# A change to a kernel

A Trainium2 kernel in raw Bass. Each change is traced through the code before it is run; then its result is given, and at the end why.

## The inputs

From the reference program:

~~~python
D_MODEL = 1024
BATCH = 1
SEQ = 512
DEPTH = 1
PLE_DIM = 256
MIX_WIDTH = D_MODEL
ATTN_WIDTH = MIX_WIDTH // 2
SGU_WIDTH = MIX_WIDTH - ATTN_WIDTH
HEAD_DIM = 64
N_ATTN_HEADS = ATTN_WIDTH // HEAD_DIM
N_SGU_GROUPS = 4
SGU_GROUP_DIM = SGU_WIDTH // N_SGU_GROUPS
SGU_CHUNK = 128
DILATION_PAIRS = ((128, 1), (512, 4), (2048, 16))
QBLK = 128
D_FF = ((8 * D_MODEL + 3 * 256 - 1) // (3 * 256)) * 256
PROJ_COLS = 3 * ATTN_WIDTH + 2 * SGU_WIDTH
EPS = 1e-6
NEG = -1e30
DEPTH_2 = 2
N_MIXERS = 2
N_A_LAYERS = (DEPTH_2 + 1) // 2
N_B_LAYERS = DEPTH_2 // 2
Q_BLOCK = 128
SB_HEADS = 16
SB_HEAD_DIM = D_MODEL // SB_HEADS
DSA_HEADS = 16
DSA_LATENT = 128
DSA_V_DIM = D_MODEL // DSA_HEADS
IDX_HEADS = 8
IDX_DIM = 64
TOPK_MAX = 256
DSA_IN = DSA_HEADS * DSA_LATENT + DSA_LATENT + IDX_HEADS * IDX_DIM + IDX_DIM + IDX_HEADS
NUM_BUCKETS = 32
MAX_DISTANCE = 128
FFN_DIM = 2816
CONV_W = 3
RMS_EPS = 1e-6
NEG_2 = -1e30
_drawn_inputs = setup_inputs
def setup_inputs(seed=0):
    out = dict(first_inputs(seed))
    for name, value in second_inputs(seed + 1).items():
        if name != "x":
            out[name + "_2"] = value
    return out
def setup_inputs(seed=0):
    import zlib
    import numpy as np
    out = dict(_drawn_inputs(seed))
    spreads = {}
    factors = {'sgu_ln_g': 3.478,
     'sgu_ln_b': 6.822,
     'b_pe_gate': 8.0,
     'ada_b_2': 6.372,
     'norm_mix_2': 6.356,
     'norm_ffn_2': 4.896,
     'dsa_q_norm_2': 8.0,
     'dsa_k_norm_2': 8.0,
     'rel_bias_2': 5.067,
     'ffn_conv_b_2': 8.0}
    for name, (base, spread) in spreads.items():
        noise = np.random.default_rng([zlib.crc32(name.encode()), seed]).standard_normal(out[name].shape)
        drawn = base * np.exp(spread * noise) if base else spread * noise
        out[name] = __import__('jax').numpy.asarray(drawn.astype(out[name].dtype))
    for name, factor in factors.items():
        out[name] = (out[name] * factor).astype(out[name].dtype)
    return out
~~~

## The kernel

This version passes the check below. Parts that the changes do not touch are left out, as marked.

~~~python
from contextlib import ExitStack
import math
import numpy as np
import concourse.bass as bass
from concourse import mybir
F32 = mybir.dt.float32
F32R = mybir.dt.float32r
BF16 = mybir.dt.bfloat16
U32 = mybir.dt.uint32
ACT = mybir.ActivationFunctionType
ALU = mybir.AluOpType
P = 128
S = 512
D = 1024
DC = D // P
TT = S // P
# ... lines 17 to 23 left out
D_HEADS, D_LAT, D_V = 16, 128, 64
IDX_HEADS, IDX_DIM = 8, 64
# ... lines 26 to 34 left out
MOD = 6 * DC
# ... lines 36 to 91 left out
    before = 0
# ... lines 93 to 109 left out
def two_blocks(nc, x_in, p_in, vecs_in, stream_in, ada_in, consts_in, bias_in, onehot_in, rel_in,
               sgu_g_in, sgu_b_in, bs_in, ws_in, c_in, scratch, out):
    ctx = ExitStack()
    def sb(name, shape, dt=F32, stack=None):
        return (stack or ctx).enter_context(nc.sbuf_tensor(name, shape, dt))
    def sem(name):
        return ctx.enter_context(nc.semaphore(name))
    with ctx:
        x = sb("x", [P, DC, S])
        a_hi = sb("a_hi", [P, DC, S], F32R)
# ... lines 120 to 123 left out
        big = sb("big", [P, 24, S])
        tmp = sb("tmp", [P, 4, S])
        with ExitStack() as first:
            y = sb("y", [P, DC, S], F32, first)
            bias = sb("bias", [P, DC, S], F32, first)
        with ExitStack() as second:
            soft = sb("soft", [P, 2 * DC, S], F32, second)
            ctx.push(second.pop_all())
# ... lines 132 to 144 left out
        n_stat = 2 * D_HEADS * TT
        neg_max = sb("neg_max", [P, n_stat])
        den = sb("den", [P, n_stat])
        rden = sb("rden", [P, n_stat])
# ... lines 149 to 158 left out
        with ExitStack() as second:
            probs_t = sb("probs_t", [P, 4, S], F32, second)
            ctx.push(second.pop_all())
        with ExitStack() as first:
            cond = sb("cond", [P, D], F32, first)
        with ExitStack() as second:
            k_lat = sb("k_lat", [P, S], F32, second)
            not_selected = sb("not_selected", [P, TT, S], BF16, second)
# ... lines 167 to 175 stand in the diff
        ones = consts[:, 1, :]
        upper = consts[:, 2, :]
        causal = consts[:, 3, :]
        strict = consts[:, 4, :]
        q_rms = squares[:, 0, 0:5 * D_HEADS * TT].rearrange("p (k n) -> p k n", k=5)
# ... lines 181 to 199 left out
        masks_ready, table_ready = sem("masks_ready"), sem("table_ready")
# ... lines 201 to 205 left out
        scaled_ready, hi_ready, lo_ready, lo_pool_ready = sem("scaled_ready"), sem("hi_ready"), sem("lo_ready"), sem("lo_pool_ready")
# ... lines 207 to 224 left out
        dq_done, q_squared, q_summed, q_scaled, q_scaled_late, q_turned, q_placed, q_placed_late = (
            sem(n) for n in ("dq_done", "q_squared", "q_summed", "q_scaled", "q_scaled_late", "q_turned", "q_placed", "q_placed_late"))
# ... lines 227 to 244 left out
        def low_done(name, c):
            mine = POOL_LOWS.get(name, ())
            if c in mine:
                return lo_pool_ready, POOL_AT[name] + mine.index(c) + 1
            return lo_ready, LOW_AT[name] + sum(k not in mine for k in range(c)) + 1
# ... lines 250 to 258 left out
        def pe_tile(pe, name, j, i, first_bank=0, norm=None):
            s = (START[name] + j) % SPLIT
            pe.wait_ge(split_ready, START[name] + 1 + i)
            counter, value = freed(name, i - 3)
            pe.wait_ge(counter, value)
# ... lines 264 to 271 left out
        def pe_tile_pair(pe, name, j, chunks, high, low, start=True, stop=True, after=None):
# ... lines 273 to 424 left out
        def pe_token_tiles(pe, name, halves=1, split=None, between=None, first_half=0):
            if name != "v" and not first_half:
                pe_begin(pe, name)
            for h in range(first_half, halves):
                for b in range(4):
# ... lines 430 to 433 left out
                    for t, k2 in ([(t, k2) for k2 in range(2) for t in range(TT)] if first else
# ... lines 435 to 444 left out
                        if split and h == t == 0:
                            pe.wait_ge(*low_done(split, k))
# ... lines 447 to 481 left out
        def pe_down(pe, name, n, norm=None):
            def chunk(j, i, start=False):
# ... lines 484 to 487 left out
                for c in (4, 5, 6, 7, 0, 1, 2, 3) if start else range(DC):
                    if start and c == 0:
                        pe_begin(pe, {"down1": "pe_proj", "down2": "qi", "down3": "end"}[name])
                    m = pe_three_passes(pe, bank[c][:], w_hi[:, s, c * P:(c + 1) * P], w_lo[:, s, c * P:(c + 1) * P],
                                        hi, lo, start, False, skip_group_check=True)
# ... lines 493 to 503 left out
            for c in range(DC):
                for i in last:
                    s, j = (START[name] + i) % SPLIT, i % 4
                    m = pe_three_passes(pe, bank[c][:], w_hi[:, s, c * P:(c + 1) * P], w_lo[:, s, c * P:(c + 1) * P],
                                        a_hi[:, j, :], a_lo[:, j, :], False, i == FC - 1, skip_group_check=True)
# ... lines 509 to 512 left out
                if norm and c == DC - 1:
                    pe_sum_group(pe, norm, 0)
        def attention(name, heads):
            sems = {k: sem(f"{name}_{k}") for k in
                    ("scores", "scaled", "masked", "exp", "rden", "normed", "turned", "copied", "copied_fourth", "out", "evac")}
# ... lines 518 to 524 stand in the diff
        def table_buf(n):
            return (square_sum[:, 0, :], square_sum[:, 1, :], squares[:, 1, :], first_rows[:])[n % 4]
        def d_table(h, cols):
            return (y if h < 8 else bias)[:, h % 8, cols - 1::-1]
        index_rows = squares[IDX_DIM:IDX_DIM + IDX_HEADS, 1, :]
        lat_sums = bank[7][:, 0:TT]
        q_sums = squares[:, 0, 5 * D_HEADS * TT:6 * D_HEADS * TT]
        def q_columns(g):
            return slice(4 * TT * g, 4 * TT * (g + 1))
        def q_tokens(g, t):
            return big[:, 4 * (g + 1) + t, :] if g < 3 else probs_t[:, t, :]
        def index_buf(n):
            return probs_t[:, n % 4, :] if n % 8 < 4 else big[:, 12 + n % 4, :]
        def out_bank(h):
            return bank[6 + (h // 2) % 2]
# ... lines 540 to 553 left out
        def a_weights(u):
            return (tmp[:, u % 4, :], y[:, 4 + u % 4, :], big[:, 4 + u % 4, :])[u // 4 % 3]
# ... lines 556 to 561 left out
        def a_copied(u):
            fourths = (u + 1) // 4 - 1
            if u < A_TURNED:
                return a_sems["copied"], u + 1
            return (a_sems["copied_fourth"], fourths) if u % 4 == 3 else (a_sems["copied"], u + 1 - fourths)
        def pe_scores(pe, first):
            for u in (first, first + 1):
                h, i = a_units[u]
                cols = P * (i + 1)
                pe.matmul(a_scores(u)[:, 0:cols], big[half(h), h // 2, i * P:(i + 1) * P],
                          big[half(h), 16 + h // 2, 0:cols], start=True, stop=True).then_inc(a_sems["scores"], 1)
        def pe_turn(pe, u):
            pe.wait_ge(a_sems["normed"], u + 1)
# ... lines 575 to 578 left out
            m.then_inc(a_sems["turned"], 1)
        def pe_first_units(pe, p):
            if p == 3:
                pe_spread(pe, "sgu")
            if p in A_SCORED_AT:
# ... lines 584 to 590 left out
                else:
                    pe.wait_ge(a_sems["normed"], first - 2)
                pe_scores(pe, first)
            if p == 13:
                pe.wait_ge(a_sems["normed"], 10)
# ... lines 596 to 600 left out
        def pe_pairs(pe):
            n = len(a_units)
            pe.wait_ge(a_sems["normed"], A_FIRST)
            for step in range(A_FIRST, n + A_TURN + 2):
# ... lines 605 to 609 left out
                if step + 2 < n and step % 2 == 0:
# ... lines 611 to 613 left out
                    else:
                        pe.wait_ge(a_sems["masked"], step)
# ... lines 616 to 627 left out
        def pe_outputs(pe, u):
            sems, units = a_sems, a_units
# ... lines 630 to 632 left out
            if h >= 4 and i == 0:
                pe.wait_ge(sems["evac"], h // 2 - 1)
            for j in range(i + 1):
                for side in range(2):
# ... lines 637 to 639 left out
                    if j == i:
                        m.then_inc(sems["out"], 1)
        def dve_mask(v, u):
            h, i = a_units[u]
            cols = P * (i + 1)
            v.wait_ge(a_sems["scores"], u + 1)
            if u >= A_FIRST:
                v.wait_ge(a_sems["turned"], u - A_FIRST + 1)
            v.tensor_tensor_reduce(a_weights(u)[:, 0:cols], a_scores(u)[:, 0:cols], bias[:, h, S - cols:S],
                                   -1.0, 3e38, ALU.add, ALU.min, neg_max[:, u:u + 1]).then_inc(a_sems["masked"], 1)
        def dve_norm(v, u):
            cols = P * (a_units[u][1] + 1)
            v.wait_ge(a_sems["exp"], u + 1)
            v.reciprocal(rden[:, u:u + 1], den[:, u:u + 1]).then_inc(a_sems["rden"], 1)
            v.wait_ge(a_sems["rden"], u + 1)
            v.tensor_scalar(a_weights(u)[:, 0:cols], a_exps(u)[:, 0:cols], rden[:, u:u + 1], None,
                            ALU.mult).then_inc(a_sems["normed"], 1)
        def dve_pairs(v):
# ... lines 658 to 673 left out
            for step in range(A_FIRST, n + A_TURN):
# ... lines 675 to 678 left out
                if step - 1 in A_GATING:
                    c = A_GATING.index(step - 1)
                    v.wait_ge(hi_ready, SPLIT_AT["sgu"] + c + 1)
                    v.tensor_tensor(a_lo[:, 4 + c, :], gating(c), f32(a_hi[:, 4 + c, :]), ALU.subtract).then_inc(lo_ready, 1)
                for u in a_turns(step):
                    if u % 4 == 3:
                        cols = P * (a_units[u][1] + 1)
                        v.wait_ge(a_sems["turned"], u + 1)
                        v.wait_ge(a_sems["out"], u - 3)
                        v.tensor_copy(y[:, u % 4, 0:cols], a_turned(u)[:, 0:cols]).then_inc(a_sems["copied_fourth"], 1)
        def act_exp(a, u):
            cols = P * (a_units[u][1] + 1)
            a.wait_ge(a_sems["masked"], u + 1)
            a.activation(a_exps(u)[:, 0:cols], a_weights(u)[:, 0:cols], ACT.Exp, bias=neg_max[:, u:u + 1],
                         scale=-1.0, accum_out=den[:, u:u + 1]).then_inc(a_sems["exp"], 1)
        def act_copy(a, u):
            cols = P * (a_units[u][1] + 1)
            a.wait_ge(a_sems["turned"], u + 1)
            if u >= 4:
                a.wait_ge(a_sems["out"], u - 3)
            a.activation(y[:, u % 4, 0:cols], a_turned(u)[:, 0:cols], ACT.Copy).then_inc(a_sems["copied"], 1)
# ... lines 700 to 704 left out
        def act_pairs(a):
            n = len(a_units)
            def evacuate(c):
                a.wait_ge(a_sems["out"], 8 * c + 8)
                a.activation(big[:, c, :], bank[6 + c % 2][:], ACT.Copy).then_inc(a_sems["evac"], 1)
            for step in range(A_FIRST, n + A_TURN):
                if step < n:
                    act_exp(a, step)
                if step in A_GATING:
                    c = A_GATING.index(step)
                    a.wait_ge(scaled_ready, T_AT["sgu"] + c + 1)
                    a.activation(a_hi[:, 4 + c, :], gating(c), ACT.Copy).then_inc(hi_ready, 1)
                for u in a_turns(step):
                    if u % 4 != 3:
                        act_copy(a, u)
# ... lines 720 to 809 stand in the diff
        B_PAIRS, B_UNITS = B_HEADS // 2, 5
        B_DENSE, B_WEIGHTS = (0, 1), 8
        B_EARLY = 6
        def b_out_bank(c):
            return bank[1 if c < B_PAIRS - 1 else 6]
        def b_place(side, j):
            return ((3 + side, 0), (side, 0), (2, 256 * side), (side, 384))[j]
        def b_bank(side, j):
            return bank[(2 + side, 4 + side, 6 + side, 4 + side)[j]], (0, 0, 0, 384)[j]
        def b_logits(u):
            return last_banks[:, :, 0:256] if u == 2 else bank[(4, 5, None, 2, 3)[u]][:]
        def b_unit(t, u):
            return t[:, u, :].rearrange("p (n s) -> p n s", n=2) if u == 2 else t[:, u, :]
        def b_values(h, j):
            return (tmp, probs_t)[h // 8][:, j, 64 * (h % 8):64 * (h % 8) + 64]
# ... lines 825 to 832 left out
        def pe_stick(pe):
            def logits(c, side, j, first):
                o, at = b_bank(side, j)
                rows = slice(64 * side, 64 * side + 64)
                i = TT - 1 - j
                pe.matmul(o[:, at:at + S - P * j], big[rows, c, i * P:(i + 1) * P], big[rows, 16 + c, 0:S - P * j],
                          start=first, stop=True, skip_group_check=True)
            def mask(side, j):
                o, at = b_bank(side, j)
                own = at + P * (TT - 1 - j)
                return pe.matmul(o[:, own:own + P], strict_b[:], ident_b[:], start=False, stop=True, skip_group_check=True)
            def logits_of_early_queries(c):
# ... lines 845 to 851 left out
                for side in range(2):
                    mask(side, 1)
                    mask(side, 3).then_inc(b_z, 1)
                mask(0, 2)
                mask(1, 2).then_inc(b_z, 1)
            def copied(c):
                pe.wait_ge(b_copied_act, 3 * c)
                pe.wait_ge(b_copied_dve, 2 * c)
            def logits_of_last_queries(c):
# ... lines 861 to 863 left out
                for side in range(2):
                    mask(side, 0).then_inc(b_z, 1)
            def turn(c):
                pe.wait_ge(b_weights, B_UNITS * (c + 1))
                for u in range(B_UNITS):
                    for side in range(2):
                        for j in range(TT):
                            if b_place(side, j)[0] != u:
                                continue
                            o, at = b_bank(side, j)
# ... lines 874 to 877 left out
            def outputs(c):
                copied(c + 1)
                pe.wait_ge(*freed("bqk", 2 * min(c + 2, B_PAIRS)))
                for j in range(TT):
                    for side in range(2):
                        u, at = b_place(side, j)
# ... lines 884 to 921 left out
        def dve_stick(v):
            def left(c, u):
                v.wait_ge(b_keep, B_UNITS * c + u + 1)
                for side in range(2):
                    for j in range(TT):
                        if b_place(side, j)[0] == u:
                            o, at = b_bank(side, j)
                            width = S - P * j
                            keys = o[:, at:at + width][:, ::-1]
# ... lines 931 to 962 left out
        def dve_low_of_bank(v, name, c, b):
            v.wait_ge(*high_done(name, c))
            v.tensor_tensor(a_lo[:, c, :], b[:], f32(a_hi[:, c, :]), ALU.subtract).then_inc(lo_ready, 1)
        def act_stick(a):
# ... lines 967 to 971 left out
            def evacuate(c):
                a.wait_ge(b_out, c + 1)
                if c < B_EARLY:
                    a.activation(big[:, c, :], b_out_bank(c)[:], ACT.Copy).then_inc(b_evac, 1)
                else:
                    a.activation(a_hi[:, c, :], b_out_bank(c)[:], ACT.Copy).then_inc(hi_ready, 1)
# ... lines 978 to 1137 left out
        def dve_diag(v, name, add=True, wait=True):
# ... lines 1139 to 1201 left out
        def act_split_hidden(a, name):
            for t in range(1, FC):
# ... lines 1204 to 1216 left out
                a.activation(a_hi[:, t % 4, :], big[:, t, :], ACT.Copy).then_inc(hi_ready, 1)
        def dve_split_hidden(v, name):
            for t in range(1, FC):
                v.wait_ge(hi_ready, SPLIT_AT[name] + t + 1)
# ... lines 1221 to 1251 left out
        def _(pool):
# ... lines 1253 to 1276 left out
            for n, (high, low) in enumerate(((half_high, half_ready), (high_ready, split_ready))):
# ... lines 1278 to 1280 left out
                pool.tensor_tensor(w_lo[:, 0, part], raw[:, 0, part], f32(w_hi[:, 0, part]), ALU.subtract).then_inc(low, 1)
# ... lines 1282 to 1300 left out
                    scale_queries(pool, g, t).then_inc(q_scaled, 1)
            split_stream(begun, START["out3"] + 3)
            pool.wait_ge(q_scaled_late, TT)
            pool.wait_ge(tables_landed, 32)
            pool.wait_ge(selected, TT)
# ... lines 1306 to 1312 stand in the diff
            split_stream(START["out3"] + 4, N_BLOCKS)
        @block.tensor
        def _(pe):
            pe.wait_ge(zeroed, 1)
            for _ in range(HOLDS):
                pe.matmul(bank[5][:, 0:P], strict_b[:], strict_b[:], start=True, stop=True, skip_group_check=True)
# ... lines 1319 to 1323 left out
            for n in range(2):
                m = pe.matmul(bank[6 + n][0:D_HEADS, 0:SPAN // 2], big_flat[0:BUCKETS + 1, 20 * S + SPAN:20 * S + SPAN + D_HEADS],
# ... lines 1326 to 1355 left out
            pe.wait_ge(*low_done("p", 1))
# ... lines 1357 to 1382 left out
            def index_scores(first):
# ... lines 1384 to 1389 left out
                for n in (first, first + 1):
                    i, h = 1 + n // IDX_HEADS, n % IDX_HEADS
                    cols = P * (i + 1)
                    pe.matmul(bank[(4, 6)[n % 2]][:, 0:cols], big[half(h), 16 + h // 2, i * P:(i + 1) * P],
                              tmp[half(h), 2 + h % 2, 0:cols], start=True, stop=True).then_inc(index_ready, 1)
# ... lines 1395 to 1411 left out
            def turn_queries(g):
                if g == 0:
                    pe.wait_ge(relu_ready, 3 * IDX_HEADS)
                else:
                    pe.wait_ge(q_placed, 4 * g)
                for t in range(TT):
                    pe.wait_ge(*((q_scaled, 4 * g + t + 1) if g < 3 else (q_scaled_late, t + 1)))
                    for h in range(4):
                        m = pe.transpose(bank[(5, 7, 4, 6)[h]][:, t * P:(t + 1) * P], q_tokens(g, t)[:, h * P:(h + 1) * P], ident)
# ... lines 1421 to 1425 left out
            for t in range(TT):
                m = pe.transpose(bank[4][:, t * IDX_HEADS:(t + 1) * IDX_HEADS], index_rows[:, t * P:(t + 1) * P],
                                 ident[IDX_DIM:IDX_DIM + IDX_HEADS, IDX_DIM:IDX_DIM + IDX_HEADS])
            m.then_inc(wi_ready, 1)
            for i in range(D_HEADS):
                dq_block(i // 4, i % 4)
                if i == 0:
                    pe.wait_ge(lat_squared, 1)
                    for t in range(TT):
                        m = pe.matmul(lat_sums[:, t:t + 1], tmp[:, 0, t * P:(t + 1) * P], ones[:, 0:1],
                                      start=t == 0, stop=True, skip_group_check=True)
# ... lines 1437 to 1440 left out
                if i in (8, 12, 14):
                    if i == 8:
                        pe.wait_ge(k_scaled, 1)
                    turn_queries((8, 12, 14).index(i))
# ... lines 1445 to 1450 left out
                    m = pe_three_passes(pe, bank[t][:], lat_hi[:, t * P:(t + 1) * P], lat_lo[:, t * P:(t + 1) * P],
                                        w_hi[:, s, h * S:(h + 1) * S], w_lo[:, s, h * S:(h + 1) * S], True, True)
                    if h == 0 or t < 3:
                        m.then_inc(uv_ready, 1)
            m.then_inc(block_done, 1)
# ... lines 1456 to 1467 stand in the diff
            pe_tiles(pe, "gu3", done=4)
            pe_down(pe, "down3", 2)
        def act_tile(a, name, n, b, dst, func=ACT.Copy, **kw):
            a.wait_ge(block_done, b + 1)
            a.activation(dst, bank[n % 4][:], func, **kw).then_inc(banks_free["act"], 1)
        def act_token_tile(a, name, h, t, dst, func=ACT.Copy, **kw):
# ... lines 1474 to 1480 left out
        def act_conv(a, layer):
            phase = "gu2" if layer == 0 else "gu3"
            a.preload_act_table(ACT.Silu)
            def turn(r, split=False):
                for jj in range(2):
                    a.wait_ge(hidden_ready, layer * FC + jj + 1 + 2 * r)
                    for g in range(2):
# ... lines 1488 to 1490 left out
                        a.activation(tmp[:, n, :], bank[n][:], ACT.Identity, bias=vecs[:, bass.ds(r * 16 + (col + 3), 1)],
                                     scale=vecs[:, bass.ds(r * 16 + (col + 2), 1)]).then_inc(conv_base, 1)
                    counter, value = freed(phase, 2 * jj + 1)
                    a.wait_ge(counter, value + 4 * r)
                    a.activation(tmp[:, 2 * jj, :], tmp[:, 2 * jj, :], ACT.Silu).then_inc(silu_ready, 1)
# ... lines 1496 to 1505 left out
        def act_stream_squares(a, name, n, tile_ready, done):
            for c in range(DC):
# ... lines 1508 to 1510 left out
                a.activation(y[:, c, :], b, ACT.Copy).then_inc(done, 1)
        @block.scalar
        def _(a):
# ... lines 1514 to 1518 left out
            for c in range(DC + 1):
                if c < DC:
                    a.wait_ge(x_landed[c * X_PARTS // DC], 16)
                    a.activation(a_hi[:, c, :], x[:, c, :], ACT.Copy, scale=vec("ln_pre_mix", c)).then_inc(hi_ready, 1)
# ... lines 1523 to 1526 left out
            a.dma_start(big[0:BUCKETS, 20:22, :].rearrange("p c s -> p (c s)")[:, SPAN:SPAN + D_HEADS], rel_in).then_inc(onehot_landed, 16)
# ... lines 1528 to 1533 left out
            a.dma_start(bias[:], bias_in).then_inc(bias_landed, 16)
# ... lines 1535 to 1540 left out
            a.activation(first_rows[:], rstd_bank[:], ACT.Copy).then_inc(first_spread, 1)
            a.wait_ge(rel_row, 1)
            for n in range(2):
                a.activation(y_flat[0:D_HEADS, n * (SPAN // 2):(n + 1) * (SPAN // 2)], bank[6 + n][0:D_HEADS, 0:SPAN // 2],
                             ACT.Copy).then_inc(rel_copied, 1)
            a.wait_ge(rel_copied, 2)
            a.dma_start(scratch, y_flat[0:D_HEADS, 0:SPAN]).then_inc(rel_stored, 16)
# ... lines 1548 to 1653 left out
            a.activation(index_rows, bank[0][IDX_DIM:IDX_DIM + IDX_HEADS, :], ACT.Copy).then_inc(wi_rows, 1)
            a.activation(tmp[64:P, 3, :], bank[0][0:64, :], ACT.Copy).then_inc(banks_free["act"], 1)
# ... lines 1656 to 1661 left out
            def token_copies(g):
                for t in range(TT):
# ... lines 1664 to 1667 left out
                    a.activation(q_tokens(g, t), bank[t][:], ACT.Copy).then_inc(banks_free["act"], 1)
            def token_squares(g, t):
# ... lines 1670 to 1672 left out
                for h in range(4):
                    n = 4 * TT * g + 4 * t + h
                    m = a.activation(tmp[:, t % 2, h * P:(h + 1) * P], q_tokens(g, t)[:, h * P:(h + 1) * P], ACT.Square,
                                     accum_out=q_sums[:, n:n + 1])
# ... lines 1677 to 1680 left out
            def place_queries(g, heads=range(4)):
                for h in heads:
                    a.wait_ge(q_turned, 4 * g + h + 1)
                    a.activation(big[:, 4 * g + h, :], bank[(5, 7, 4, 6)[h]][:], ACT.Copy).then_inc(q_placed, 1)
            a.wait_ge(block_done, START["lat"] + 1)
            a.activation(tmp[:, 0, :], bank[3][:], ACT.Square).then_inc(lat_squared, 1)
            a.activation(lat_hi[:], bank[3][:], ACT.Copy).then_inc(lat_split, 1)
            a.activation(k_lat[:], bank[3][:], ACT.Copy).then_inc(banks_free["act"], 1)
            a.wait_ge(wi_ready, 1)
            a.activation(wi[:].rearrange("p t h -> p (t h)"), bank[4][:, 0:TT * IDX_HEADS], ACT.Copy,
                         scale=IDX_HEADS ** -0.5).then_inc(wi_taken, 1)
# ... lines 1692 to 1722 left out
            for h in range(2):
                if h:
                    q_root(3)
                    a.preload_act_table(ACT.Exp)
                for t in range(TT):
                    if h == 0 or t < 3:
                        a.wait_ge(uv_ready, 4 * h + t + 1)
# ... lines 1730 to 1739 stand in the diff
        def dve_ada(v, m, column, factors=None):
            w = y_flat[:, m * D:(m + 1) * D]
            v.tensor_tensor_reduce(w, w, cond[:] if factors is None else factors, 1.0, 0.0, ALU.mult, ALU.add, column).then_inc(ada_done, 1)
        def dve_ada_column(v, n):
            v.wait_ge(ada_landed[n % 4], 16 * (n // 4 + 1))
            dve_ada(v, n % 4, mods[:, n:n + 1])
        def dve_conv(v, layer):
            phase = "gu2" if layer == 0 else "gu3"
            def turn(r, split=False):
                for jj in range(2):
                    for g in range(2):
# ... lines 1751 to 1753 left out
                        v.scalar_tensor_tensor(tmp[:, n, 1:S], bank[n][:, 0:S - 1], vecs[:, bass.ds(r * 16 + (col + 1), 1)],
                                               tmp[:, n, 1:S], ALU.mult, ALU.add).then_inc(conv_step, 1)
                        v.wait_ge(conv_step, layer * 2 * FC + n + 1 + 4 * r)
                        v.scalar_tensor_tensor(tmp[:, n, 2:S], bank[n][:, 0:S - 2], vecs[:, bass.ds(r * 16 + col, 1)],
                                               tmp[:, n, 2:S], ALU.mult, ALU.add).then_inc(banks_free["dve"], 1)
                    counter, value = freed(phase, 2 * jj + 2)
                    v.wait_ge(counter, value + 4 * r)
                    v.wait_ge(silu_ready, FC + layer * FC + jj + 1 + 2 * r)
                    v.tensor_tensor(big[:, bass.ds(r * 2 + jj, 1), :].rearrange("p o s -> p (o s)"), tmp[:, 2 * jj, :],
                                    tmp[:, 2 * jj + 1, :], ALU.mult).then_inc(hidden_ready, 1)
# ... lines 1764 to 1768 left out
        def dve_residual(v, update, layer, which, ready, norm=None):
            for c in range(DC):
                ready(c)
                v.scalar_tensor_tensor(x[:, c, :], bank[c][:], mod(layer, which, c), x[:, c, :], ALU.mult,
                                       ALU.add).then_inc(x_ready, 1)
# ... lines 1774 to 1777 left out
        def dve_residual_halves(v, update, layer, which):
            def add_tile(c, o, cols):
                v.scalar_tensor_tensor(x[:, c, cols], o, mod(layer, which, c), x[:, c, cols], ALU.mult, ALU.add).then_inc(x_ready, 1)
# ... lines 1781 to 1791 left out
        def dve_halved_norm(v, name, gain, shift, whole_tile, late_tiles):
            group = square_sum[:, GROUP_AT[name] % 2, :]
            def add_piece(p):
# ... lines 1795 to 1802 left out
                v.tensor_tensor(dst, half_sum[:, cols], squares[:, added % 2, cols], ALU.add).then_inc(sq_added, 1)
# ... lines 1804 to 1808 left out
            def scale(h, c):
# ... lines 1810 to 1813 left out
            def low(h, c):
                v.wait_ge(hi_ready, SPLIT_AT[name] + DC * h + c + 1)
                v.scalar_tensor_tensor(a_lo[:, c, tokens_of(h)], scaled_half(c), shift(c), f32(a_hi[:, c, tokens_of(h)]), ALU.add,
                                       ALU.subtract).then_inc(lo_ready, 1)
# ... lines 1818 to 1850 left out
        def _(v):
# ... lines 1852 to 2012 left out
            for n in range(4):
                layer, which = n // 2, (1, 4)[n % 2]
                name = ("norm_mix_2", "norm_ffn_2")[n % 2]
                at = layer * MOD + which * DC
                v.scalar_tensor_tensor(gains[:, n, :], mods[:, at:at + DC], 1.0, vec(name, layer * DC, DC), ALU.add,
                                       ALU.mult).then_inc(mods_ready, 1)
            def gate(o, p, c, tiles, cols):
# ... lines 2020 to 2022 left out
                v.tensor_tensor(x[:, c:c + tiles, cols], x[:, c:c + tiles, cols], o, ALU.add).then_inc(x_ready, tiles)
# ... lines 2024 to 2034 left out
            v.wait_ge(*low_done("mix1", DC - 2))
            v.wait_ge(*low_done("mix1", DC - 1))
# ... lines 2037 to 2041 left out
            def index_add(n):
# ... lines 2043 to 2050 left out
                v.scalar_tensor_tensor(big[:, 20 + i, 0:cols], index_buf(n)[:, 0:cols], wi[:, i, h:h + 1], big[:, 20 + i, 0:cols],
                                       ALU.mult, ALU.add).then_inc(index_added, 1)
            def top_round(n):
                i, turn = 1 + n // (TOPK // 8), n % (TOPK // 8)
                cols = P * (i + 1)
                scores = big[:, 20 + i, 0:cols]
# ... lines 2057 to 2060 left out
                v.max(top8[:], scores).then_inc(top_step, 1)
                v.wait_ge(top_step, 2 * n + 1)
                v.match_replace(scores, top8[:], scores, TAKEN).then_inc(top_step, 1)
                if turn == TOPK // 8 - 1:
                    v.wait_ge(top_step, 2 * n + 2)
                    v.tensor_scalar(not_selected[:, i, 0:cols], scores, TAKEN, NEG, ALU.not_equal, ALU.mult).then_inc(selected, 1)
# ... lines 2067 to 2072 left out
            v.tensor_tensor(lat_lo[:], k_lat[:], f32(lat_hi[:]), ALU.subtract).then_inc(lat_split, 1)
            v.wait_ge(k_rstd_ready, 1)
            v.scalar_tensor_tensor(k_lat[:], k_lat[:], kq_gain[:, 0:1], rstd_bank[:], ALU.mult, ALU.mult).then_inc(k_scaled, 1)
# ... lines 2076 to 2089 left out
            for t in range(2, TT):
                v.wait_ge(*freed("dq", 4 * 3 + t + 1))
                for h in range(4):
                    n = 4 * TT * 3 + 4 * t + h
                    q = q_tokens(3, t)[:, h * P:(h + 1) * P]
                    v.tensor_tensor_reduce(tmp[:, 2 + t % 2, h * P:(h + 1) * P], q, q, 1.0, 0.0, ALU.mult, ALU.add, q_sums[:, n:n + 1]).then_inc(q_summed, 1)
            v.wait_ge(q_summed, 4 * 2)
            v.wait_ge(q_squared, 4 * 3 + 2)
            q_inverse(3)
            for t in range(TT):
                scale_queries(v, 3, t).then_inc(q_scaled_late, 1)
            for h in range(2, 4):
# ... lines 2102 to 2109 stand in the diff
            dve_residual(v, "down3", 1, 5, lambda c: wait_down(v, 2, c))
def constant_tiles():
    i = np.arange(P)
    row, col = i[:, None], i[None, :]
    tiles = {"ident": row == col, "ones": np.ones((P, P)), "upper": col >= row,
# ... lines 2115 to 2133 left out
def tile_blocks(w):
    k, n = w.shape
    return w.reshape(k // P, P, n // P, P).transpose(2, 1, 0, 3).reshape(n // P, P, k)
def token_blocks(w):
    k, n = w.shape
# ... lines 2139 to 2141 left out
def pair_blocks(w):
    n = w.shape[1] // 2
# ... lines 2144 to 2203 left out
~~~

## The check

Each version is built for the chip and then run in the instruction-level simulator with its race detector on. The run must end, and the outputs must be finite and agree with the reference within bounds. A version can fail by a data race, a semaphore race, a deadlock, NaN or inf, wrong values, a read of memory that it has not written, or a refusal by the build. The simulator fills memory that was never written with NaN and refuses most reads of bytes that still belong to an earlier tile.

## Change 1, to the kernel above

~~~diff
--- before.py
+++ after.py
@@ -167,9 +167,9 @@
             lat_hi = sb("lat_hi", [P, S], F32R, second)
             lat_lo = sb("lat_lo", [P, S], F32R, second)
             ctx.push(second.pop_all())
-        bank = [ctx.enter_context(nc.psum_tensor(f"bank{i}", [P, S], F32)) for i in range(6)]
-        last_banks = ctx.enter_context(nc.psum_tensor("bank6", [P, 2, S], F32))
-        bank += [last_banks[:, i, :] for i in range(2)]
+        two_banks = [ctx.enter_context(nc.psum_tensor(f"bank{i}", [P, 2, S], F32)) for i in range(0, 8, 2)]
+        bank = [two_banks[i // 2][:, i % 2, :] for i in range(8)]
+        last_banks = two_banks[3]
         rstd_bank = bank[5]
         cond_bank = last_banks[:].rearrange("p n s -> p (n s)")
         ident = consts[:, 0, :]
@@ -518,7 +518,7 @@
             units = [(2 * pair + side, i) for pair in range(heads // 2) for i in range(TT) for side in range(2)]
             return sems, units
         a_sems, a_units = attention("a", A_HEADS)
-        d_sems, d_units = attention("d", D_HEADS)
+        d_units = [(2 * pair + side, i) for pair in range(D_HEADS // 2) for i in range(TT) for side in range(2)]
         masked_units = [(h, i) for h, i in d_units if i]
         def prepared(h, i):
             return masked_units.index((h, i))
@@ -720,90 +720,104 @@
                     elif u >= 11 and u % 8 == 3:
                         evacuate(u // 8 - 1)
             evacuate(A_HEADS // 2 - 1)
-        def score_bank(u):
-            return bank[(0, 1, 2, 4)[u % 4]]
-        D_NORM, D_TURN, D_COPY, D_OUT, D_HIGH, D_LOW = 2, 4, 3, 5, 9, 11
-        def pe_attention(pe, sems, units, queries, keys, values, probs, evacuated, ready=()):
-            n = len(units)
+        D_STEPS = [(c, i) for c in range(D_HEADS // 2) for i in range(TT)]
+        D_TURN, D_OUT = 2, 4
+        D_NORM, D_COPY, D_EVACUATE = 1, 3, 5
+        d_scores, d_masked, d_exp, d_rden, d_normed, d_turned, d_copied, d_out = (
+            sem(f"d_{k}") for k in ("scores", "masked", "exp", "rden", "normed", "turned", "copied", "out"))
+        def d_place(q):
+            i = D_STEPS[q][1]
+            if i < 2:
+                return bank[i].rearrange("p (n s) -> p n s", n=2)[:, :, 0:P * (i + 1)]
+            return two_banks[i - 1][:, :, 0:P * (i + 1)]
+        def d_weights(t, q):
+            return t[:, 2 * (q % 2):2 * (q % 2) + 2, 0:P * (D_STEPS[q][1] + 1)]
+        def d_statistic(t, q, side=0, n=1):
+            at = n_stat // 2 + 2 * q + side
+            return t[:, at:at + n]
+        def pe_attention(pe):
+            n = len(D_STEPS)
             for step in range(n + D_OUT):
                 if step < n:
-                    h, i = units[step]
+                    c, i = D_STEPS[step]
                     cols = P * (i + 1)
-                    if step >= 4:
-                        pe.wait_ge(sems["normed"], step - 3)
-                    if step == 3:
-                        for counter, value in ready:
-                            pe.wait_ge(counter, value)
-                    pe.matmul(score_bank(step)[:, 0:cols], queries(h, i), keys(h, cols), start=True, stop=True).then_inc(sems["scores"], 1)
-                if D_TURN <= step < n + D_TURN:
-                    u = step - D_TURN
-                    h, i = units[u]
-                    pe.wait_ge(sems["normed"], u + 1)
-                    if u >= 2:
-                        pe.wait_ge(sems["copied"], u - 1)
-                    for j in range(i + 1):
-                        m = pe.transpose(bank[(3, 5)[u % 2]][:, j * P:(j + 1) * P], tmp[:, u % 4, j * P:(j + 1) * P], ident)
-                    m.then_inc(sems["turned"], 1)
-                u = step - D_OUT
-                if u >= 0 and u % 2:
-                    h, i = units[u]
-                    pe.wait_ge(sems["copied"], u + 1)
-                    if h >= 4 and i == 0:
-                        pe.wait_ge(*evacuated(h // 2 - 2))
+                    if step >= TT:
+                        pe.wait_ge(d_copied, step - TT + 1)
+                    if step == TT - 1:
+                        pe.wait_ge(q_placed, 14)
+                        pe.wait_ge(q_placed_late, 2)
+                    for side in range(2):
+                        pe.matmul(d_place(step)[:, side, :], big[:, 2 * c + side, i * P:(i + 1) * P], k_lat[:, 0:cols],
+                                  start=True, stop=True, skip_group_check=True).then_inc(d_scores, 1)
+                q = step - D_OUT
+                if q >= 0:
+                    c, i = D_STEPS[q]
+                    pe.wait_ge(d_copied, q + 1)
+                    if c >= 2 and i == 0:
+                        pe.wait_ge(*low_done("dattn", c - 2))
                     for j in range(i + 1):
                         for side in range(2):
-                            o = out_bank(h)[64 * side:64 * side + 64, i * P:(i + 1) * P]
-                            m = pe.matmul(o, values(h - 1 + side, j), probs(u - 1 + side)[:, j * P:(j + 1) * P], start=j == 0, stop=j == i)
-                            if j == i:
-                                m.then_inc(sems["out"], 1)
-        def dve_attention(v, sems, units, tables, base, low, prepared):
-            n = len(units)
-            for step in range(n + D_LOW):
-                u = step - D_LOW
-                if u >= 0 and units[u][0] % 2 and units[u][1] == TT - 1:
-                    low(v, units[u][0] // 2)
+                            h = 2 * c + side
+                            m = pe.matmul(out_bank(h)[64 * side:64 * side + 64, i * P:(i + 1) * P],
+                                          big[:, 16 + 2 * j + h // 8, 64 * (h % 8):64 * (h % 8) + 64],
+                                          d_weights(probs_t, q)[:, side, j * P:(j + 1) * P], start=j == 0, stop=j == i)
+                    m.then_inc(d_out, 1)
+                q = step - D_TURN
+                if 0 <= q < n:
+                    pe.wait_ge(d_normed, q + 1)
+                    for side in range(2):
+                        for j in range(D_STEPS[q][1] + 1):
+                            m = pe.transpose(d_place(q)[:, side, j * P:(j + 1) * P], d_weights(tmp, q)[:, side, j * P:(j + 1) * P], ident)
+                    m.then_inc(d_turned, 1)
+        def dve_attention(v):
+            n = len(D_STEPS)
+            for step in range(n + D_EVACUATE):
                 if step < n:
-                    h, i = units[step]
+                    c, i = D_STEPS[step]
                     cols = P * (i + 1)
-                    v.wait_ge(sems["scores"], step + 1)
-                    table = tables(h, cols)
-                    if i:
-                        v.wait_ge(table_ready, prepared(h, i) + 1)
-                        table = table_buf(prepared(h, i))[:, 0:cols]
-                    b = score_bank(step)[:, 0:cols]
-                    v.tensor_tensor_reduce(b, b, table, -1.0, 3e38, ALU.add, ALU.min,
-                                           neg_max[:, base + step:base + step + 1]).then_inc(sems["masked"], 1)
-                u = step - D_NORM
-                if 0 <= u < n:
-                    h, i = units[u]
-                    cols = P * (i + 1)
-                    v.wait_ge(sems["exp"], u + 1)
-                    v.reciprocal(rden[:, base + u:base + u + 1], den[:, base + u:base + u + 1]).then_inc(sems["rden"], 1)
-                    v.wait_ge(sems["rden"], u + 1)
-                    if u >= 4:
-                        v.wait_ge(sems["turned"], u - 3)
-                    v.tensor_scalar(tmp[:, u % 4, 0:cols], score_bank(u)[:, 0:cols], rden[:, base + u:base + u + 1], None,
-                                    ALU.mult).then_inc(sems["normed"], 1)
-        def act_attention(a, sems, units, probs, base, evacuate):
-            n = len(units)
-            for step in range(n + D_HIGH):
+                    for side in range(2):
+                        h = 2 * c + side
+                        v.wait_ge(d_scores, 2 * step + side + 1)
+                        table = d_table(h, cols)
+                        if i:
+                            v.wait_ge(table_ready, prepared(h, i) + 1)
+                            table = table_buf(prepared(h, i))[:, 0:cols]
+                        b = d_place(step)[:, side, :]
+                        v.tensor_tensor_reduce(b, b, table, -1.0, 3e38, ALU.add, ALU.min,
+                                               d_statistic(neg_max, step, side)).then_inc(d_masked, 1)
+                q = step - D_NORM
+                if 0 <= q < n:
+                    v.wait_ge(d_exp, 2 * q + 2)
+                    v.reciprocal(d_statistic(rden, q, n=2), d_statistic(den, q, n=2)).then_inc(d_rden, 1)
+                    v.wait_ge(d_rden, q + 1)
+                    if q >= 2:
+                        v.wait_ge(d_turned, q - 1)
+                    scores = d_place(q)
+                    v.tensor_tensor(d_weights(tmp, q), scores, d_statistic(rden, q, n=2).unsqueeze(2).broadcast_to(list(scores.shape)),
+                                    ALU.mult).then_inc(d_normed, 1)
+                q = step - D_EVACUATE
+                if q >= 0 and D_STEPS[q][1] == TT - 1:
+                    dve_low_of_bank(v, "dattn", D_STEPS[q][0], out_bank(2 * D_STEPS[q][0]))
+        def act_attention(a):
+            n = len(D_STEPS)
+            for step in range(n + D_EVACUATE):
+                q = step - D_COPY
+                if 0 <= q < n:
+                    a.wait_ge(d_turned, q + 1)
+                    if q >= 2:
+                        a.wait_ge(d_out, q - 1)
+                    a.activation(d_weights(probs_t, q), d_place(q), ACT.Copy).then_inc(d_copied, 1)
                 if step < n:
-                    cols = P * (units[step][1] + 1)
-                    b = score_bank(step)[:, 0:cols]
-                    a.wait_ge(sems["masked"], step + 1)
-                    a.activation(b, b, ACT.Exp, bias=neg_max[:, base + step:base + step + 1],
-                                 scale=-1.0, accum_out=den[:, base + step:base + step + 1]).then_inc(sems["exp"], 1)
-                u = step - D_COPY
-                if 0 <= u < n:
-                    cols = P * (units[u][1] + 1)
-                    a.wait_ge(sems["turned"], u + 1)
-                    if u >= 4:
-                        a.wait_ge(sems["out"], u - 3)
-                    a.activation(probs(u)[:, 0:cols], bank[(3, 5)[u % 2]][:, 0:cols], ACT.Copy).then_inc(sems["copied"], 1)
-                u = step - D_HIGH
-                if u >= 0 and units[u][0] % 2 and units[u][1] == TT - 1:
-                    a.wait_ge(sems["out"], u + 1)
-                    evacuate(a, units[u][0] // 2)
+                    for side in range(2):
+                        b = d_place(step)[:, side, :]
+                        a.wait_ge(d_masked, 2 * step + side + 1)
+                        a.activation(b, b, ACT.Exp, bias=d_statistic(neg_max, step, side),
+                                     scale=-1.0, accum_out=d_statistic(den, step, side)).then_inc(d_exp, 1)
+                q = step - D_EVACUATE
+                if q >= 0 and D_STEPS[q][1] == TT - 1:
+                    c = D_STEPS[q][0]
+                    a.wait_ge(d_out, q + 1)
+                    a.activation(a_hi[:, c, :], out_bank(2 * c)[:], ACT.Copy).then_inc(hi_ready, 1)
         b_z, b_take, b_keep, b_left, b_weights, b_turned, b_copied_act, b_copied_dve, b_out, b_evac, b_high_pool = (
             sem(f"b_{k}") for k in ("scores", "take", "keep", "left", "weights", "turned", "copied_act", "copied_dve", "out", "evac", "high_pool"))
         y_flat = y[:].rearrange("p c s -> p (c s)")
@@ -1306,7 +1320,7 @@
             for n, (h, i) in enumerate(masked_units):
                 cols = P * (i + 1)
                 if n >= 4:
-                    pool.wait_ge(d_sems["masked"], d_units.index(masked_units[n - 4]) + 1)
+                    pool.wait_ge(d_masked, d_units.index(masked_units[n - 4]) + 1)
                 pool.tensor_tensor(table_buf(n)[:, 0:cols], d_table(h, cols), not_selected[:, i, 0:cols], ALU.add).then_inc(table_ready, 1)
                 if n == 3:
                     split_stream(START["out3"] + 3, START["out3"] + 4)
@@ -1456,12 +1470,7 @@
             turn_queries(3)
             pe.wait_ge(*freed("uv", 8))
             pe.wait_ge(q_placed, 12)
-            pe_attention(pe, d_sems, d_units,
-                         lambda h, i: big[:, h, i * P:(i + 1) * P],
-                         lambda h, cols: k_lat[:, 0:cols],
-                         lambda h, j: big[:, 16 + 2 * j + h // 8, 64 * (h % 8):64 * (h % 8) + 64],
-                         lambda u: probs_t[:, u % 4, :],
-                         lambda c: low_done("dattn", c), ready=((q_placed, 14), (q_placed_late, 2)))
+            pe_attention(pe)
             pe_tiles(pe, "out3", "dattn", end=4)
             pe_late_halves(pe, "out3", "ffn1")
             pe_early_halves(pe, "gu3", "ffn1", "out3")
@@ -1730,10 +1739,8 @@
                     else:
                         a.wait_ge(block_done, START["uv"] + 1)
                     a.activation(big[:, 16 + 2 * t + h, :], bank[t][:], ACT.Copy).then_inc(banks_free["act"], 1)
-            def d_evacuate(a, c):
-                a.activation(a_hi[:, c, :], bank[6 + c % 2][:], ACT.Copy).then_inc(hi_ready, 1)
             place_queries(3, range(2))
-            act_attention(a, d_sems, d_units, lambda u: probs_t[:, u % 4, :], n_stat // 2, d_evacuate)
+            act_attention(a)
             act_halved_norm(a, "out3", "ffn1", lambda c: mod(1, 3, c))
             act_conv(a, 1)
             act_split_hidden(a, "down3")
@@ -2102,8 +2109,7 @@
                 v.wait_ge(q_turned, 12 + h + 1)
                 v.tensor_copy(big[:, 12 + h, :], bank[(5, 7, 4, 6)[h]][:]).then_inc(q_placed_late, 1)
             v.wait_ge(tables_landed, 32)
-            dve_attention(v, d_sems, d_units, d_table, n_stat // 2, prepared=prepared,
-                          low=lambda v, c: dve_low_of_bank(v, "dattn", c, bank[6 + c % 2]))
+            dve_attention(v)
             dve_halved_norm(v, "ffn1", lambda c: gains[:, 3, c:c + 1], lambda c: mod(1, 3, c), *dve_residual_halves(v, "out3", 1, 2))
             dve_conv(v, 1)
             dve_split_hidden(v, "down3")
~~~

### Trace

1. Hunks in order.
- PSUM: six one-bank tensors plus `last_banks` become four two-bank tensors; `bank[i]` is now a view.
- `attention("d", ...)` goes and `d_units` is built inline.
- The D routines are rewritten: 32 `D_STEPS`, each covering two heads, with scores, exponentials and transposes all in `d_place(q)`. Eight `d_*` semaphores replace the old ones. Weights go to `tmp` and `probs_t` in two slots of two rows.
- Pool waits on `d_masked` instead of `d_sems["masked"]`.
- The PE, ACT and DVE calls are shortened and `d_evacuate` is removed.

2. PSUM layout. Four tensors of [128, 2, 512] fp32 take 4 KiB each, 16 KiB in all, which is the whole partition as before. `bank[5]` is `two_banks[2][:, 1, :]`, and `last_banks` is `two_banks[3]`, still banks 6 and 7. Both `bank[n][:]` and row slices work on a view, as they already did for banks 6 and 7.

3. Names. Does anything still need `d_sems`, `score_bank` or the removed constants? The printed users are replaced. The body of `a_scores` is left out, so a use of `score_bank` there cannot be judged.

4. Places. i=0 gives bank 0, columns 0:128 and 256:384. i=1 gives bank 1, columns 0:256 and 256:512. i=2 gives banks 2 and 3, and i=3 gives banks 4 and 5. Each matmul output stays in one bank. Outputs use banks 6 and 7.

5. First trips on PE. Steps 0 to 2 have no place wait. Banks 0 to 3 last held the uv tiles, and `freed("uv", 8)` precedes the call. Step 3 needs banks 4 and 5, with `q_placed, 14` and `q_placed_late, 2` ahead of it. Those also cover banks 6 and 7 before output 0 at step 4, and heads 12 to 15 for steps 24 and later.

6. Reuse of a place. Step 4 returns to bank 0 after `d_copied >= 1`, so copy 0 is finished. Step 17 waits for 14, which is copy 13 in bank 1. Step 31 waits for 28, copy 27 in banks 4 and 5. The transposes of q overwrite scores only after `d_normed, q + 1`, whose instruction has read both sides.

7. SBUF slots. q=0 uses rows 0 and 1, q=1 rows 2 and 3. DVE writes q=2 after `d_turned >= 1`, ACT writes it after `d_out >= 1`; each count proves q=0 finished. Before q=0, ACT's squares in `tmp` are covered by the printed `q_squared` wait, DVE's own by `q_summed`. `probs_t` held the group 3 tokens, read by `turn_queries(3)`, which is ahead of the transpose signalling `d_turned` on in-order PE matmuls.

8. Statistics. Columns run from 64 to 64+2*31+1 = 127, inside `n_stat` = 128. The reciprocal waits for `2 * q + 2` exponentials, and the multiply waits for `d_rden`. The multiply has one PSUM input and one broadcast SBUF input, both shaped [128, 2, cols]. ACT and DVE read two banks at once for i of 2 or 3; the Trainium skill's advanced-details page says one instruction may read several.

9. Circular waits, step 17. PE scores 17 need copy 13, which ACT issues at its step 16 before exp 16; that copy needs turn 13 from PE step 15. PE turn 15 needs norm 15, issued by DVE at step 16 after mask 16, whose scores came from PE step 16. Norm 15 needs exp 15, behind copy 12 and evacuation 10, which is no evacuation because i is 2. For pair 2, output 8 at PE step 12 waits on the low of pair 0, issued at DVE step 8 after ACT evacuates q=3. No cycle appears.

10. Last trips. PE ends at step 35 with output 31, and its last turn is at step 33. ACT and DVE end at step 36, which evacuates q=31. Output 31 requires `d_copied` 32, so banks 0 to 5 are drained before `pe_tiles` follows.

11. Pool counts. `d_units` runs pair, i, side, and its index equals 2*step+side. At n=4 the old unit is (0,2), index 4 in `d_units`: (0,0), (1,0), (0,1), (1,1), (0,2). That label is wrong: `masked_units[0]` is (0,1), index 2, so the wait is 3, exactly the mask that read buffer 0.

12. Accumulation bits. The scores of side 1 in bank 0 use start=True and clear the bits of side 0. Nothing accumulates onto side 0 later, so the values survive. The output sides lie on partitions 0:64 and 64:128, in different quadrants.

13. Bank sharing in time. For i=0 PE issues side 0 with `.then_inc(d_scores, 1)`, then side 1 into the same bank at column 256. DVE waits only for `2 * step + side + 1`; at step 0 that is 1. It may then read and write bank 0 columns 0:128 while the second matmul writes columns 256:384. No wait separates them.

14. The next pair repeats it. ACT waits for `d_masked >= 1` and runs Exp in place on bank 0 side 0. DVE, after `d_scores >= 2`, runs its reduce in place on bank 0 side 1. Nothing orders ACT's side 0 against DVE's side 1. At step 1 both overlaps recur in bank 1, and so on through steps 4, 5, up to 28 and 29. Steps with i of 2 or 3 put the sides in different banks and escape.

15. Does disjointness of columns close this? The Trainium skill's PSUM page says two engines on one bank and quadrant at once collide even at disjoint columns, with ACT against DVE included. All 128 partitions are involved. The removed code gave each unit its own `score_bank`, so each handoff there was a whole bank. The merged i=0 and i=1 places lose that separation, while the counters still release one side at a time.

16. Weighing. Slots, counts, table buffers and progress all close. The byte ranges are ordered too. What remains open is the bank conflict in banks 0 and 1, first met at D step 0 between PE's side 1 matmul and DVE's side 0 mask, then between DVE and ACT. If the detector works on bytes alone the version would pass; if it works by bank, this is reported first. The forecast is a race of the bank-conflict kind, held with moderate confidence.

Verdict before the run: it fails with a data race (chance of passing: 46 in 100).

### Result

The version failed with a data race.

~~~text
PsumBankConflict: PSUM bank conflict (core 0): DVE READ(bank0) and the earlier PE WRITE(bank0) both use PSUM bank 0, partitions 0-31, and nothing orders them: the earlier instruction is PE instruction #6562 and engine DVE is only synchronized with PE instructions through #6561.
Prior Instruction I-5883 :  PE Matmult out=[dt.float32@bank0_set+256:[[1024, 128], [1, 128]]] in=[dt.float32@k_lat_set:[[512, 128], [1, 128]], dt.float32@big_set+512:[[12288, 128], [1, 128]]] start_tensor_calc=True stop_tensor_calc=True tile_size=(128, 128) tile_position=(0, 0)  update:S[d_scores]++1
Current Instruction I-11524 : DVE TENSOR_TENSOR_REDUCE_ADD_MIN wait:S[d_scores]>=1 out=[dt.float32@bank0_set:[[1024, 128], [1, 128]], dt.float32@neg_max_set+64:[[128, 128], [1, 1]]] in=[dt.float32@bank0_set:[[1024, 128], [1, 128]], dt.float32@y_set+127:[[4096, 128], [-1, 128]], 300000000000000000000000000000000000000, -1] isa_opcode=174 verify=True op_name=TENSOR_TENSOR_REDUCE_ADD_MIN rd1_en=True subdim=0 shape=CustomDveShape.TTSS imm2=0.0 row=2 perf_max=0 stateful=False 
~~~

## Trying a fix

Steps 13 and 14 found it. PE #6562 is D step 0's side 1 matmul at `bank0_set+256`; DVE, having waited `d_scores>=1`, is synchronized only through #6561, side 0. Both handoffs, `d_scores` and `d_masked`, must cover both sides whenever `i` is 0 or 1.

~~~diff
--- before.py
+++ after.py
@@ -778,5 +778,5 @@
                     for side in range(2):
                         h = 2 * c + side
-                        v.wait_ge(d_scores, 2 * step + side + 1)
+                        v.wait_ge(d_scores, 2 * step + (side + 1 if i > 1 else 2))
                         table = d_table(h, cols)
                         if i:
@@ -811,5 +811,5 @@
                     for side in range(2):
                         b = d_place(step)[:, side, :]
-                        a.wait_ge(d_masked, 2 * step + side + 1)
+                        a.wait_ge(d_masked, 2 * step + (side + 1 if D_STEPS[step][1] > 1 else 2))
                         a.activation(b, b, ACT.Exp, bias=d_statistic(neg_max, step, side),
                                      scale=-1.0, accum_out=d_statistic(den, step, side)).then_inc(d_exp, 1)
~~~

In banks 0 and 1, DVE now starts after both PE matmuls and ACT after both masks; the later handoffs through `d_exp`, `d_normed`, `d_turned` and `d_copied` already cover both sides. PE issues both scores together, and Pool's table waits name earlier masks, so no cycle arises. The remaining risk is a fault after D step 0 that the stop hid, in an initial bank or buffer reuse behind left-out lines. Chance of passing: 83 in 100.

The patched version passed the check.

The pass confirms that the two waits order the scores and masks in banks 0 and 1. It does not show each hunk needed, since no run tested one alone, and the patched version was not run on a chip. The patch cures the fault with real orderings. At i of 0 and 1 it gives up overlapping a side's work with its partner's previous stage, while i of 2 and 3 keep theirs. No other printed place needs mending.

## Why change 1 failed

The deciding rule is the one on the Trainium skill's PSUM page: two engines may not use one bank and 32-partition quadrant unordered, even at disjoint columns. In the passing kernel each unit had a whole bank, `bank[(0, 1, 2, 4)[u % 4]]`, for its scores, so a count of one unit released a whole bank.

A chip would be at risk too. The page reports error 1004, wrong reads and mostly dropped engine writes for such overlaps. How often these would meet there is not run.

The trace in hindsight. The forecast was right. Steps 13 and 15 decided it.

Step 9 is false in "behind copy 12 and evacuation 10". ACT issues exp 15 at step 15 after copy 12, and that step's evacuation slot, q=10, comes after the exp. The slot before exp 15 is q=9, where i is 1, so nothing is evacuated and no cycle follows. Step 11 corrected its own label, and its value 3 is right.

Step 3 left `a_scores` open because its lines are left out. The patched version built and ran to the end with those lines unchanged, so no missing name stopped it. The message also settles step 16's doubt: the detector works by bank and quadrant. Step 14's second pair was never reported, because the run stopped at the first; it follows from the printed waits, and the patched version orders it.

To carry over. When a change packs two separately signalled tiles into one PSUM bank and the same 32-partition quadrants, check that any two accesses to them from different engines are ordered, reads included and even where their columns are disjoint.
